# A change to a kernel

A Trainium2 kernel in Tile. Each change is traced through the code before it is run; then its result is given, and at the end why.

## The inputs

From the reference program:

~~~python
D_MODEL = 1024
BATCH = 1
SEQ = 512
DEPTH = 2
DEC_BATCH = 8
DEC_SEQ = 8
PAST_LEN = 4096
PAGE_SIZE = 128
N_MIXERS = 2
N_A = (DEPTH + 1) // 2
N_B = DEPTH // 2
A_WIDTH = 2 * D_MODEL
A_CONV = 3
B_WIDTH = 2 * D_MODEL
B_CONV = 4
B_HEADS = 4
B_DK = B_WIDTH // B_HEADS
B_DV = B_WIDTH // B_HEADS
B_CHUNK = 64
RMS_EPS = 1e-6
LN_EPS = 1e-5
kernel_name = "hybrid_shortconv_mlstm_step"
_drawn_inputs = setup_inputs
def setup_inputs(seed: int = 0) -> dict:
    key = jax.random.key(seed)
    ks = jax.random.split(key, 24)
    f32 = jnp.float32
    def nrm(k, shape, scale):
        return jax.random.normal(k, shape, f32) * scale
    ig_bias = nrm(ks[19], (N_B, B_HEADS), 0.1)
    fg_bias = jnp.linspace(3.0, 6.0, B_HEADS, dtype=f32)[None, :] + nrm(ks[20], (N_B, B_HEADS), 0.01)
    return {
        'x_prompt': nrm(ks[0], (BATCH, SEQ, D_MODEL), 1.0),
        'x_sample': nrm(ks[1], (DEC_BATCH, DEC_SEQ, D_MODEL), 1.0),
        'state_conv_a': nrm(ks[2], (N_A, DEC_BATCH, A_CONV - 1, A_WIDTH), 1.0),
        'state_conv_b': nrm(ks[3], (N_B, DEC_BATCH, B_CONV - 1, B_WIDTH), 1.0),
        'state_C': nrm(ks[4], (N_B, DEC_BATCH, B_HEADS, B_DK, B_DV), B_DK ** -0.5),
        'state_n': nrm(ks[5], (N_B, DEC_BATCH, B_HEADS, B_DK), B_DK ** -0.5),
        'state_m': nrm(ks[6], (N_B, DEC_BATCH, B_HEADS), 1.0),
        'norm_w': 1.0 + nrm(ks[7], (DEPTH, D_MODEL), 0.02),
        'final_norm_w': 1.0 + nrm(ks[8], (D_MODEL,), 0.02),
        'a_w_in': nrm(ks[9], (N_A, D_MODEL, 4 * A_WIDTH), D_MODEL ** -0.5),
        'a_conv_w': nrm(ks[10], (N_A, A_CONV, A_WIDTH), A_CONV ** -0.5),
        'a_w_out': nrm(ks[11], (N_A, A_WIDTH, D_MODEL), A_WIDTH ** -0.5),
        'b_w_in': nrm(ks[12], (N_B, D_MODEL, 2 * B_WIDTH), D_MODEL ** -0.5),
        'b_conv_w': nrm(ks[13], (N_B, B_CONV, B_WIDTH), B_CONV ** -0.5),
        'b_conv_b': nrm(ks[14], (N_B, B_WIDTH), 0.02),
        'b_w_q': nrm(ks[15], (N_B, B_WIDTH, B_HEADS * B_DK), B_WIDTH ** -0.5),
        'b_w_k': nrm(ks[16], (N_B, B_WIDTH, B_HEADS * B_DK), B_WIDTH ** -0.5),
        'b_w_v': nrm(ks[17], (N_B, B_WIDTH, B_HEADS * B_DV), B_WIDTH ** -0.5),
        'b_w_if': nrm(ks[18], (N_B, 3 * B_WIDTH, 2 * B_HEADS), (3 * B_WIDTH) ** -0.5),
        'b_b_if': jnp.concatenate([ig_bias, fg_bias], axis=-1),
        'b_skip': 1.0 + nrm(ks[21], (N_B, B_WIDTH), 0.02),
        'b_onorm_w': 1.0 + nrm(ks[22], (N_B, B_WIDTH), 0.02),
        'b_w_out': nrm(ks[23], (N_B, B_WIDTH, D_MODEL), B_WIDTH ** -0.5),
    }
def setup_inputs(seed=0):
    import zlib
    import numpy as np
    out = dict(_drawn_inputs(seed))
    spreads = {}
    factors = {}
    for name, (base, spread) in spreads.items():
        noise = np.random.default_rng([zlib.crc32(name.encode()), seed]).standard_normal(out[name].shape)
        drawn = base * np.exp(spread * noise) if base else spread * noise
        out[name] = __import__('jax').numpy.asarray(drawn.astype(out[name].dtype))
    for name, factor in factors.items():
        out[name] = (out[name] * factor).astype(out[name].dtype)
    return out
~~~

## The kernel

This version passes the check below. Parts that the changes do not touch are left out, as marked.

~~~python
from collections import deque
from contextlib import ExitStack, nullcontext
import numpy as np
import concourse.bass as bass
from concourse import mybir
F32 = mybir.dt.float32
F32R = mybir.dt.float32r
BF16 = mybir.dt.bfloat16
AF = mybir.ActivationFunctionType
ALU = mybir.AluOpType
PSUM = bass.MemoryType.PSUM
DRAM = bass.MemoryType.DRAM
P = 128
D = 1024
W = 2048
KD = D // P
NW = W // P
NH = 4
NP = 512
NS = 64
NT = NP + NS
BIG = 2.0 ** 100
KSCALE = 512.0 ** -0.5
HALVES = ((0, 256, 256), (256, 576, 512))
COLS = {}
# ... lines 26 to 31 left out
NCOL = _n
CST = {}
# ... lines 34 to 38 left out
NCST = _n
N_SLOT = 70
HT = NT // 2
PACE = 6.9
NSQ = 4
# ... lines 44 to 46 left out
LAG = 6
AHEAD = 2
FH = 2
SECOND = tuple(range(2, 16))
FI = 1
EARLY = 6.9
NEARLY = 5
SLOTS = {}
WARM = 28
KEEP = 3
def trunk(tc, io):
    nc = tc.nc
    ctx = ExitStack()
    with ctx:
        act = ctx.enter_context(tc.tile_pool(name="act", bufs=N_SLOT))
        wpool = ctx.enter_context(tc.tile_pool(name="wpool", bufs=2))
        const = ctx.enter_context(tc.tile_pool(name="const", bufs=1))
        small = ctx.enter_context(tc.tile_pool(name="small", bufs=2))
        accs = [None, None]
        bank_tag = ["blk"]
        def accumulators(name, blocks=None):
            for i in (1,) if blocks is None else (1, 0):
                if accs[i] is not None:
                    accs[i][0].close()
                    accs[i] = None
            for i in (0, 1) if blocks else (1,):
                stack = ctx.enter_context(ExitStack())
                accs[i] = stack, stack.enter_context(tc.tile_pool(name=f"{name}{i}", bufs=4, space=PSUM))
        loads = {}
        def load_buffers(tag, name, bufs=None):
            for t in ("C", "raw") if tag == "raw" else ("C",):
                if t in loads:
                    loads.pop(t)[0].close()
            stack = ctx.enter_context(ExitStack())
            loads[tag] = stack, stack.enter_context(tc.tile_pool(name=name, bufs=1)), bufs
        def load_tile(name, tag):
            uid[0] += 1
            return loads[tag][1].tile([P, 2, 512], F32, name=f"{name}{uid[0]}", tag=tag, bufs=loads[tag][2])
        dram = ctx.enter_context(tc.tile_pool(name="dram", bufs=1, space=DRAM))
        uid = [0]
        layer0 = [False]
        def X(n=NT, name="x"):
            uid[0] += 1
            if layer0[0]:
                return loads["C"][1].tile([P, n], F32, name=f"{name}{uid[0]}", tag="X", bufs=7)
            if name == "pu":
                return T(n, name=name)
            return loads["C"][1].tile([P, n], F32, name=f"{name}{uid[0]}", tag=name, bufs=3 if name == "ws" else 1)
        def T(n=NT, dt=F32, name="t"):
            uid[0] += 1
            SLOTS[f"{name}{uid[0]}"] = n
            return act.tile([P, n], dt, name=f"{name}{uid[0]}", tag="T")
        def R(n=NT, name="r"):
            return T(n, F32R, name)
        def mm(name="mm"):
            uid[0] += 1
            return accs[1][1].tile([P, 1024], F32, name=f"{name}{uid[0]}", tag="mm", bufs=2)
        def block(name="blk"):
            uid[0] += 1
            return accs[0][1].tile([P, 512], F32, name=f"{name}{uid[0]}", tag="blk", bufs=4)[:, 0:HT]
        def bank(name="b"):
            uid[0] += 1
            return accs[bank_tag[0] == "b1"][1].tile([P, 512], F32, name=f"{name}{uid[0]}", tag=bank_tag[0], bufs=4)
        def S(shape, dt=F32, name="s", bufs=2):
            uid[0] += 1
            return small.tile(shape, dt, name=f"{name}{uid[0]}", tag=name, bufs=bufs)
        def flat(acc, n=NT):
            return acc[:, 256:256 + n]
# ... lines 115 to 118 left out
        cols = const.tile([P, NCOL], F32, name="cols")
        cst = const.tile([P, NCST], F32, name="cst")
        g16 = const.tile([16, 42], F32, name="g16")
        def col(name, i=0):
            return cols[:, COLS[name] + i:COLS[name] + i + 1]
        def c(name, a=0, b=None):
            o, n = CST[name]
            return cst[:, o + a:o + (n if b is None else b)]
        last_hi, last_act = [], [None]
        def split(src, scale=None, n=NT):
            hi, lo = R(n, "hi"), R(n, "lo")
            if scale is None:
                nc.scalar.copy(hi, src)
                nc.vector.tensor_tensor(lo, src, hi.bitcast(F32), ALU.subtract)
            else:
                last_hi[:] = [nc.scalar.activation(hi, src, AF.Copy, scale=scale).ins]
                nc.vector.scalar_tensor_tensor(lo, src, scale, hi.bitcast(F32), ALU.mult, ALU.subtract)
            return hi, lo
        latest = [None]
        def later_load(**kw):
            with tc.issue_after(latest[0]):
                load(**kw)
        work = deque()
        def run(n=1):
            for _ in range(min(n, len(work))):
                work.popleft()()
        slow = deque()
        def drip():
            if slow:
                slow.popleft()()
        stream = deque()
        clock = [0.0, None]
        def tick(us):
            if clock[1] is not None:
                clock[0] += us
                while stream and clock[0] >= clock[1]:
                    clock[0] -= clock[1]
                    stream.popleft()[1]()
                    if len(stream) == 32 - NEARLY:
                        clock[1] = PACE
        def weight_tile():
            return load_tile("wr", "raw").rearrange("p a (k x) -> p (a k) x", x=P)
        def split_weights(raw, i, keep=False):
            if keep:
                hi, lo = [R(512, n).rearrange("p (k x) -> p k x", x=P) for n in ("kh", "kl")]
            else:
                uid[0] += 1
                hi = wpool.tile([P, 4, P], F32R, name=f"wh{uid[0]}", tag="hi", bufs=4)
                lo = wpool.tile([P, 4, P], F32R, name=f"wl{uid[0]}", tag="lo", bufs=4)
            last_act[0] = nc.scalar.copy(hi, raw[:, 4 * i:4 * i + 4, :]).ins
            nc.vector.tensor_tensor(lo, raw[:, 4 * i:4 * i + 4, :], hi.bitcast(F32), ALU.subtract)
            return hi, lo
        def raw_weights(chunk):
            raw = weight_tile()
            latest[0] = load(out=raw, in_=io["wts"][chunk]).ins
            return raw
        def weights(chunk, keep=False, raw=None):
            if raw is None:
                raw = raw_weights(chunk)
            return [split_weights(raw, i, keep) for i in range(2)]
        def step(acc, w, xs, k, first, last, parts=HALVES):
            hi, lo = w[k // 4]
            xh, xl = xs[k]
            for p, (a, x) in enumerate(((hi, xh), (hi, xl), (lo, xh))):
                for i, j, o in parts:
                    nc.tensor.matmul(acc[:, o:o + j - i], a[:, k % 4, :], x[:, i:j], start=(first and k == 0 and p == 0),
                                     stop=(last and k == 7 and p == 2))
        def products(acc, w, xs, first, last, pops=(), parts=HALVES, hook=None):
            fence = nullcontext
            for k in range(8):
                if hook and hook[0] == k:
                    ins = hook[1]()
                    fence = lambda: tc.issue_after(ins)
                with fence():
                    step(acc, w, xs, k, first, last, parts)
                if k in pops:
                    run()
                tick(0.735 if len(parts) == 2 else 0.36)
        def gemm(chunk0, nchunk, xs, pops=()):
            acc = mm("acc")
            for c_ in range(nchunk):
                products(acc, weights(chunk0 + c_), xs[8 * c_:8 * c_ + 8], c_ == 0, c_ == nchunk - 1, pops)
            return acc
        def parts_of(src):
            uid[0] += 1
            n = src.shape[1]
            hi, lo = [wpool.tile([P, n, P], F32R, name=f"w{t[0]}{uid[0]}", tag=t if n == 4 else t[0] + "x",
                                 bufs=4 if n == 4 else 2) for t in ("hi", "lo")]
            last_act[0] = nc.scalar.copy(hi, src).ins
            nc.vector.tensor_tensor(lo, src, hi.bitcast(F32), ALU.subtract)
            return hi, lo
        def mixed(xa, xb):
            a, b = T(name="fa"), T(name="fb")
            nc.vector.tensor_tensor(a[:, 0:HT], xa[:, 0:HT], xa[:, HT:NT], ALU.subtract)
            nc.vector.tensor_tensor(a[:, HT:NT], xb[:, HT:NT], a[:, 0:HT], ALU.add)
            nc.vector.tensor_tensor(b[:, 0:HT], xa[:, HT:NT], xb[:, HT:NT], ALU.subtract)
            nc.vector.tensor_tensor(b[:, HT:NT], xb[:, 0:HT], a[:, HT:NT], ALU.subtract)
            return split(a), split(b)
        def blocks_of(a, b, b11, xb):
            (ah, al), (bh, bl), (xh, xl) = a, b, xb
            f, g = slice(0, HT), slice(HT, NT)
            return {"t1": (ah[:, f], al[:, f]), "t2": (ah[:, g], al[:, g]), "t3": (bh[:, f], bl[:, f]),
                    "t4": (bh[:, g], bl[:, g]), "b11": b11, "b21": (xh[:, f], xl[:, f]), "b22": (xh[:, g], xl[:, g])}
        def forms(xa, xb):
            a, b = mixed(xa, xb)
            o = R(name="hl")
            nc.scalar.copy(o[:, 0:HT], xa[:, 0:HT])
            nc.vector.tensor_tensor(o[:, HT:NT], xa[:, 0:HT], o[:, 0:HT].bitcast(F32), ALU.subtract)
            return blocks_of(a, b, (o[:, 0:HT], o[:, HT:NT]), split(xb))
        ahead_of = {}
        def block_sums(r1, r2, n):
            a11, a12, a21, a22 = [r[:, i:n:2, :] for r in (r1, r2) for i in range(2)]
            s1, s2 = ([X(512, name="ws").rearrange("p (k x) -> p k x", x=P) for _ in range(2)] if n == 8 else
                      X(512, name="ws").rearrange("p (s k x) -> s p k x", s=2, x=P))
            nc.vector.tensor_tensor(s1, a21, a22, ALU.add)
            nc.vector.tensor_tensor(s2, s1, a11, ALU.add)
            return a11, a12, a21, a22, s1, s2
# ... lines 236 to 255 left out
        def block_pair(c1, c2, fs, xs, out1, out2, add, mid=None, then=None, pops=0, groups=None,
# ... lines 257 to 265 left out
            def product(bank_, block_, form, start):
                ws = [parts_of(g[block_]) for g in groups]
                for n, (w, g) in enumerate(zip(ws, fs)):
                    for j, forms_ in enumerate(g):
                        hi, lo = forms_[form]
                        for i, (a, x) in enumerate(((w[0], hi), (w[0], lo), (w[1], hi))):
                            nc.tensor.matmul(bank_, a[:, j, :], x, start=(start and n + j + i == 0),
                                             stop=(n == len(groups) - 1 and j == len(g) - 1 and i == 2), skip_group_check=True)
            def add_up(out, block_):
                for g in groups:
                    tt(g[out], g[out], g[block_], ALU.add)
# ... lines 277 to 291 left out
            product(bx, a12, "b21", False)
            if not layer0[0]:
                add_up(a21, a11)
            run(pops)
            if pops:
                drip()
            product(by, a21, "t3", False)
            if xs is None or add:
                nc.scalar.copy(p, by)
            else:
# ... lines 302 to 306 left out
            run(pops)
            mid = list(mid or ())
            for go in mid[0:2]:
                go()
# ... lines 311 to 313 left out
            if add:
# ... lines 315 to 320 left out
                return
            if xs is None:
                tt(o22, p, m5, ALU.subtract)
                nc.scalar.copy(o11, bx)
# ... lines 325 to 343 left out
        def mark(w, x):
            for b in [block("mark") for _ in range(4)]:
                nc.tensor.matmul(b, w, x, start=True, stop=True)
        def plain(ba, bb, chunk, xs, start, w=()):
            w = w or weights(chunk)
            n = 4 * len(w)
            for k in range(n):
                (hi, lo), (xh, xl) = w[k // 4], xs[k]
                for i, (a, x) in enumerate(((hi, xh), (hi, xl), (lo, xh))):
                    for b, t in ((ba, 0), (bb, HT)):
                        nc.tensor.matmul(b, a[:, k % 4, :], x[:, t:t + HT], start=bool(start) and k == 0 and i == 0,
# ... lines 355 to 359 left out
        def gemm_pair(c1, c2, fs, xs, out1, out2, mid=None, then=None, pops=0):
            if (c1, c2) not in ahead_of:
                block_weights(c1, c2)
            block_pair(c1, c2, fs, xs, out1, out2, False, mid, then, pops)
        def gemm_first(c1, c2, fs, xs, out1, out2, mid, then):
            mid = [go() for go in mid]
            for c_, o in ((c1, out1), (c2, out2)):
                ba, bb = block(), block()
                plain(ba, bb, c_ + 1, xs, True)
                nc.scalar.copy(o[:, 0:HT], ba)
                nc.scalar.copy(o[:, HT:NT], bb)
            work.extend([lambda: None, *mid])
            block_pair(c1, c2, fs[0:4], None, out1, out2, True, then=then, pops=1)
        def sumsq(ssq, x, first, eng=nc.vector):
            if first:
                nc.scalar.activation(ssq, x, AF.Square)
            else:
                q = T(name="sq")
                nc.scalar.activation(q, x, AF.Square)
                eng.tensor_tensor(ssq, ssq, q, ALU.add)
        last_diag, last_sum = [], []
        def rms_columns(ssq, b, fast=False):
            n = ssq[0].shape[1] // b
            sums = bank("sums")[0:b, 0:n]
            for j, t in enumerate(ssq):
                for i in range(n):
                    last_sum[:] = [nc.tensor.matmul(sums[:, i:i + 1], t[:, b * i:b * i + b], c("ones", 0, 1), start=(i + j == 0),
                                                    stop=(i == n - 1 and j == len(ssq) - 1), skip_group_check=True).ins]
            m = S([P, 4], name="ms")[0:b, 0:n]
            nc.vector.tensor_scalar(m, sums, 1.0 / D, 1e-6, ALU.mult, ALU.add)
            r = S([P, 4], name="rs")[0:b, 0:n]
            if fast:
                nc.scalar.activation(r, sums, AF.Abs_reciprocal_sqrt, bias=col("eps")[0:b, :], scale=1.0 / D)
                t = S([P, 4], name="ts")[0:b, 0:n]
                nc.vector.scalar_tensor_tensor(t, r, -0.5, m, ALU.mult, ALU.mult)
# ... lines 395 to 399 left out
        def rms_spread(r):
            b, n = r.shape
            diag = T(b * n, name="diag")[0:b, :].rearrange("p (i t) -> p i t", t=b)
            acc = bank("rms")[:, 0:b * n]
            for i in range(n):
                last_diag[:] = [nc.vector.tensor_scalar(diag[:, i, :], ident[0:b, 0:b], r[:, i:i + 1], None, ALU.mult).ins]
                last_sum[:] = [nc.tensor.matmul(acc[:, b * i:b * i + b], c("ones")[0:b, :], diag[:, i, :],
                                                start=True, stop=True).ins]
            return acc
        def conv_steps(cv, u, ext, taps):
            n = len(taps)
            h = n - 1
            cs = cv[:, NP:NT].rearrange("p (b t) -> p b t", t=8)
            def first():
                nc.scalar.activation(cv, u, AF.Copy, scale=taps[h])
                nc.vector.tensor_copy(ext[:, :, h:h + 8], u[:, NP:NT].rearrange("p (b t) -> p b t", t=8))
            def tap(s):
                nc.vector.scalar_tensor_tensor(cv[:, s:NP], u[:, 0:NP - s], taps[h - s], cv[:, s:NP],
                                               ALU.mult, ALU.add)
                nc.vector.scalar_tensor_tensor(cs, ext[:, :, h - s:h - s + 8], taps[h - s], cs, ALU.mult, ALU.add)
            return [first] + [lambda s=s: tap(s) for s in range(1, n)]
        def conv(*args):
            for go in conv_steps(*args):
                go()
        load(out=cols, in_=io["cols"])
        half_ = const.tile([P, 8], F32, name="half")
        nc.gpsimd.memset(half_, -0.5)
        warm = const.tile([P, 256], BF16, name="warm")
        nc.vector.memset(warm, 0.0)
        def warm_up(n):
            b = bank("warm")
            for _ in range(n):
                ins = nc.tensor.matmul(b[:, 0:256], warm[:, 0:128], warm, start=True, stop=True).ins
            return ins
        accumulators("acc0", True)
        load_buffers("raw", "raw0", 4)
# ... lines 436 to 441 left out
        for k in range(KD):
            x = T(name="x")
            latest[0] = load(out=x, in_=io["xT"][k]).ins
            xs.append(x)
            if k in (0, 3):
                for c_ in range(2):
                    i = 4 * (k // 3)
                    latest[0] = load(out=raw01[c_][:, i:i + 4, :], in_=io["wts"][c_][:, i:i + 4, :]).ins
        acc01 = [mm("acc") for _ in range(2)]
        for k in range(KD):
            h1.append(split(xs[k], col("norm0", k)))
            if k in (0, 3):
                with tc.issue_after(last_hi[0]):
                    for c_ in range(2):
                        w01[c_].append(split_weights(raw01[c_], k // 3, True))
# ... lines 457 to 466 left out
        def raw_product(acc, w=None):
            if w is not None:
                products(acc, w, h1, True, True)
            raws.append(T(name="raw"))
            return nc.scalar.copy(raws[-1], flat(acc)).ins
        fs = []
        def first_blocks(j):
            for x, i in ((xs[2 * j], 2 * j), (xs[2 * j + 1], 2 * j + 1)):
                nc.vector.tensor_scalar(x, x, col("norm0", i), None, ALU.mult)
            b11 = [x[:, 0:HT] for x in h1[2 * j]]
            fs.append(blocks_of(*mixed(xs[2 * j], xs[2 * j + 1]), b11, h1[2 * j + 1]))
        raw_product(acc01[0])
        with tc.issue_after(raw_product(acc01[1])):
            w3 = weights(3)
            for k in range(NSQ, KD):
# ... lines 482 to 492 left out
        cpa = const.tile([P, NW, 2], F32, name="cpa")
# ... lines 494 to 496 left out
        for f in range(NW):
# ... lines 498 to 502 left out
            def gated(u=u, c_=cx[0], x=cx[1]):
                nc.vector.tensor_tensor(c_, c_, rb2, ALU.mult)
                nc.vector.tensor_tensor(u, x, c_, ALU.mult)
            def saved(u=u, cv=cv, f=f):
                nc.gpsimd.tensor_copy(cpa[:, f, :], u[:, NP - 2:NP])
                nc.vector.tensor_tensor(cv, cv, rb, ALU.mult)
# ... lines 509 to 512 left out
            if second:
                block_weights(4 * f + 2, 4 * f + 3)
            zb = [raw_weights(4 * f + i) for i in (2, 3)] if f and not second else None
            if f + 1 < NW:
                cx = [T(name="cx") if f < 11 else X(name="cx") for _ in range(2)]
            if f == 0:
# ... lines 519 to 525 left out
                mark(h1[0][0][:, 0:P], h1[0][0][:, 0:HT])
            elif f + 1 < NW:
                block_pair(4 * f + 4, 4 * f + 5, fs, None, *cx, False, pops=1)
            run(len(work))
            if 0 < f < NW - 2:
                block_weights(4 * f + 8, 4 * f + 9)
            def product(i):
                if f == 0:
                    return raws[i]
                acc = mm("acc")
                products(acc, weights(4 * f + i, raw=zb[i - 2]), h1, True, True)
                return flat(acc)
# ... lines 538 to 554 left out
        x1s = dram.tile([KD, P, NT], F32, name="x1s")
# ... lines 556 to 565 left out
        cpb = const.tile([P, NW, 3], F32, name="cpb")
        xcs = dram.tile([NW, P, NT], F32, name="xcs")
# ... lines 568 to 578 left out
        for f in range(NW):
# ... lines 580 to 595 left out
            if f >= 8:
                xm.append(split(u))
            elif f % 2:
                fm.append(forms(us[f - 1], u))
            cv = []
            def begin(f=f, u=u, ext_f=ext_f, cv=cv):
                cv.append(T(name="xc"))
                cv.extend(conv_steps(cv[0], u, ext_f, [col(f"cb{j}", f) for j in range(4)]))
                cv[1]()
            def end(f=f, u=u, ext=ext, cv=cv):
                nc.gpsimd.tensor_copy(cpb[:, f, :], u[:, NP - 3:NP])
                nc.scalar.activation(cv[0], cv[0], AF.Silu, bias=col("cbias", f))
                store_act(out=xcs[f], in_=cv[0])
                if f % 4 == 3:
                    store(out=io["exb_out"][f // 4], in_=ext)
                if f == NW - 1:
                    store(out=io["cpb_out"], in_=cpb)
# ... lines 613 to 619 left out
        def gates(group, tiles):
            w = S([P, P], name="wif")
            later_load(out=w, in_=io["wif"][group])
            for a, b, _ in HALVES:
                g = bank("g")
                for j in range(4):
                    nc.tensor.matmul(g[32 * j:32 * j + 32, 0:b - a], w[:, 32 * j:32 * j + 32], tiles[j][:, a:b],
                                     start=True, stop=True)
                if (a, group) == (0, 0) or (b, group) == (NT, 0):
                    nc.vector.tensor_copy(gacc[:, a:b], g[:, 0:b - a])
                else:
                    nc.vector.tensor_tensor(gacc[:, a:b], g[:, 0:b - a], gacc[:, a:b], ALU.add)
        def spread(t, dup, copy=nc.gpsimd.tensor_copy):
            for u in range(2):
                copy(
                    dup[:, 128 * u:128 * u + 128].rearrange("p (g s t) -> p g s t", g=4, s=4),
                    t[:, NP + 32 * u:NP + 32 * u + 32].rearrange("p (g t) -> p g t", t=8)
                    .unsqueeze(2).broadcast_to([P, 4, 4, 8]))
        def by_token(t, dup, scale, prompt, sample):
            pa, pb = bank("ta"), bank("tb")
            for it in range(4):
                nc.tensor.transpose(pa[:, 128 * it:128 * it + 128], t[:, 128 * it:128 * it + 128], ident)
            for u in range(2):
                nc.tensor.transpose(pb[:, 128 * u:128 * u + 128], dup[:, 128 * u:128 * u + 128], ident)
            ta, tb = T(512, name="ta"), T(256, name="tb")
            nc.scalar.activation(ta, pa, AF.Copy, scale=scale)
            nc.vector.tensor_scalar(tb, pb[:, 0:256], scale, None, ALU.mult)
            store_act(out=prompt, in_=ta.rearrange("p (i d) -> p i d", d=128))
            store(out=sample, in_=tb.rearrange("p (u d) -> p u d", d=128))
        vps = [dram.tile([P, 4, 512], F32, name=f"vps{h}") for h in range(NH)]
        kps = [dram.tile([4, P, 512], F32, name=f"kps{h}") for h in range(NH)]
        vss = [dram.tile([P, 2, 512], F32, name=f"vss{h}") for h in range(NH)]
        kss = [dram.tile([P, 2, 512], F32, name=f"kss{h}") for h in range(NH)]
# ... lines 653 to 656 left out
        def later_tile(f):
            x = T(name="x")
            later_load(out=x, in_=xcs[f])
            return x
        def mixed_load(j):
            xa, xb = later_tile(2 * j), later_tile(2 * j + 1)
            return lambda: fc.append(forms(xa, xb))
        def mixed_blocks(j):
            mixed_load(j)()
        def tokens(h, dt, v):
            dup = T(256, name="dup")
            spread(v, dup)
            s = slice(128 * dt, 128 * dt + 128)
            work.append(lambda: by_token(v, dup, 1.0, vps[h][:, :, s], vss[h][:, :, s]))
        for h in range(NH):
            vt = []
            for dt in (0, 2):
                f = 4 * h + dt
                pair = [T(name="v") for _ in range(2)]
                gemm_pair(96 + 2 * f, 98 + 2 * f, fm, xm, *pair, mid=[lambda j=j: mixed_blocks(j) for j in range(4)] if f == NW - 2 else None,
                          then=(100 + 2 * f, 102 + 2 * f) if f < NW - 2 else (176, 178))
                for i, v in enumerate(pair):
                    vt.append(v)
                    tokens(h, dt + i, v)
                if 4 <= f < 12:
                    work.extend(lambda f=8 + f - 4 + i: xc.append(split(later_tile(f))) for i in range(2))
            work.append(lambda h=h, vt=vt: gates(h, vt))
        assert not slow
        Sc, qcs = {}, {}
        FAR = (3, 0, 1)
        far = {h: [dram.tile([P, 512], F32, name=f"far{h}{i}") for i in range(3)] for h in FAR}
        nst = const.tile([P, NH, 2, 4, 4], F32, name="nst")
        def query_norm(st, dt, q):
            if dt == 0:
                st["qn"] = S([P, P], name="qn", bufs=3)
                nc.gpsimd.memset(st["qn"], 0.0)
            t = S([P, 64], name="qm")
            v = [a.rearrange("p (u g t) -> p u g t", u=2, t=8) for a in (q[:, NP:NT], t)]
            o = st["qn"].rearrange("p (g x) -> p g x", x=32)
            nc.gpsimd.tensor_tensor(v[1], v[0], nst[:, st["h"], :, dt, :].unsqueeze(3).broadcast_to([P, 2, 4, 8]), ALU.mult)
            for u in range(2):
                d = o[:, :, 8 * u:8 * u + 8]
                if dt:
                    nc.gpsimd.tensor_tensor(d, d, v[1][:, u], ALU.add)
                else:
                    nc.gpsimd.tensor_copy(d, v[1][:, u])
        later_load(out=nst.rearrange("p h u d g -> p (h u d g)"), in_=io["nst"])
        def unit(h, u, dt):
            uid[0] += 1
            halves = []
            for i in range(2):
                t = load_tile("c", "C")
                later_load(out=t, in_=io["cs"][(h * 2 + u) * 4 + dt][:, 2 * i:2 * i + 2])
                halves.append(t)
            return halves
        def query_state(st, ct, i):
            u, dt = divmod(i, 4)
            if i == 0:
                st["q"] = bank("qa")
            for g in (2, 3, 0, 1):
                nc.tensor.matmul(st["q"][32 * g:32 * g + 32, :],
                                 st["qp"][dt // 2][:, dt % 2, 128 * u + 32 * g:128 * u + 32 * g + 32],
                                 ct[g // 2][:, g % 2, :], start=(i == 0), stop=(i == 7))
            if i == 7:
                pn = bank("qn")
                nc.tensor.matmul(pn[:, 0:1], st["qn"], c("ones", 0, 1), start=True, stop=True)
                qc = T(513, name="qc")
                nc.scalar.copy(qc[:, 0:512], st["q"])
                nc.vector.tensor_copy(qc[:, 512:513], pn[:, 0:1])
                qcs[st["h"]] = qc
        def scores(st, dt):
            if dt == 0:
                st["s"] = [bank("s") for _ in range(3)]
            sb = st["s"]
            kh, kl = split(st["kt"][dt][:, 0:NP], n=NP)
            qh, ql = split(st["qt"][dt][:, 0:NP], n=NP)
            for p, (a, b) in enumerate(((kh, qh), (kh, ql), (kl, qh))):
                ends = dict(start=(dt == 0 and p == 0), stop=(dt == 3 and p == 2))
                nc.tensor.matmul(sb[0], a[:, 0:128], b[:, 0:512], **ends)
                nc.tensor.matmul(sb[1][:, 0:384], a[:, 128:256], b[:, 128:512], **ends)
                nc.tensor.matmul(sb[2][:, 0:256], a[:, 256:384], b[:, 256:512], **ends)
                nc.tensor.matmul(sb[1][:, 384:512], a[:, 384:512], b[:, 384:512], start=False, stop=ends["stop"],
                                 skip_group_check=True)
        def sample_scores(st, u):
            sb = st["s"]
            for dt in range(4):
                nc.tensor.matmul(sb[2][:, 256 + 128 * u:384 + 128 * u],
                                 st["kd"][dt // 2][:, 256 * (dt % 2) + 128 * u:256 * (dt % 2) + 128 * u + 128],
                                 st["qp"][dt // 2][:, dt % 2, 128 * u:128 * u + 128], start=(dt == 0), stop=(dt == 3))
            if u == 1:
                ss = [T(512, name="S") for _ in range(3)]
                nc.scalar.activation(ss[0], sb[0], AF.Copy, scale=KSCALE)
                nc.vector.tensor_scalar(ss[1], sb[1], KSCALE, None, ALU.mult)
                nc.scalar.activation(ss[2], sb[2], AF.Copy, scale=KSCALE)
                if st["h"] in far:
                    for t, d in zip(ss, far[st["h"]]):
                        store(out=d, in_=t)
                else:
                    Sc[st["h"]] = ss
        def second_norm(ms):
            for m in ms:
                nc.vector.scalar_tensor_tensor(xs[m], xs[m], col("norm1", m), rb, ALU.mult, ALU.mult)
                h2.append(split(xs[m]))
        h2 = []
        met = [(h, i) for h in FAR for i in range(8)]
        waiting = []
        def meet(h, i):
            query_state(heads[h], waiting.pop(), i)
            n = met.index((h, i)) + 1
            if n < len(met):
                waiting.append(unit(met[n][0], *divmod(met[n][1], 4)))
        heads = [dict(h=h, kt=[], qt=[], kd=[], qp=[]) for h in range(NH)]
        order = [4 * h + dt for h in (3, 0, 1, 2) for dt in range(4)]
        for h in (3, 0, 1, 2):
            st = heads[h]
            for dt in range(4):
                f = 4 * h + dt
                k, q = T(name="k"), T(name="q")
                def next_stage():
                    for m in range(KD):
                        x = T(name="x")
                        load(out=x, in_=x1s[m])
                        xs.append(x)
                    run(len(work))
                    second_norm(range(KD))
                if (h, dt) == (2, 3):
                    xs = []
                then = next(((128 + 4 * g, 130 + 4 * g, True) for i, g in enumerate(order) if i and order[i - 1] == f), None)
                if (h, dt) == (3, 0):
                    gemm_first(128 + 4 * f, 130 + 4 * f, fc, xc, k, q, [lambda j=j: mixed_load(j) for j in (4, 5)], then)
# ... lines 787 to 821 left out
        def z_tile(pops=()):
            f = sum(len(x) for x in zs.values())
            acc = gemm(192 + f, 1, h2, pops)
            z = T(name="z")
            if table:
                silu(z, flat(acc))
            else:
                nc.scalar.copy(z, flat(acc))
            zs[f // 4].append(z)
        table, last_silu, raw_z = [], [], []
        def silu(out, src):
            with tc.issue_after(table[0]):
                last_silu[:] = [nc.scalar.activation(out, src, AF.Silu).ins]
        def silu_table():
            with tc.issue_after(last_exp[0].ins):
                table.append(nc.scalar.preload_act_table_set("silu_and_others").ins)
            raw_z.extend(t for h in range(NH) for t in zs[h])
        keep = T(name="keep")
        load(out=keep[0:16, :], in_=io["keep"])
        G = {}
        def bt(ap):
            return ap.rearrange("p (b t) -> p b t", t=8)
        def gt(ap):
            return ap.rearrange("p (g t) -> p g t", t=8)
# ... lines 846 to 850 left out
        Rs, Rp, pick = R(name="Rs"), R(128, name="Rp"), const.tile([48, 16], F32R, name="pick")
# ... lines 852 to 855 left out
        def gate_rows():
# ... lines 857 to 873 left out
            for b in range(8):
                s = slice(NP + 8 * b, NP + 8 * b + 8)
                nc.vector.tensor_tensor_scan(M[:, s], lf[:, s], ig[:, s], g16[:, 2 + b:3 + b], ALU.add, ALU.max)
            store(out=io["m_out"], in_=M)
# ... lines 878 to 889 left out
            for u in range(2):
                tok = slice(32 * u, 32 * u + 32)
                def perm(row):
                    return bs[row:row + 16, 0:128].rearrange("p (g x) -> p g x", x=32)[:, :, 8 * u:8 * u + 8]
                def dupd(row):
                    return bs[row:row + 16, 128 + 128 * u:256 + 128 * u].rearrange("p (g s t) -> p g s t", g=4, s=4)
# ... lines 896 to 927 left out
        def decay_scores(h, t):
            eye = masks[:, 0:128]
            def onehot(r):
                return pick[:, r:r + 1].broadcast_to([48, P])
# ... lines 932 to 939 left out
            if t == 2:
                for u in range(2):
                    s = slice(256 + 128 * u, 384 + 128 * u)
                    nc.tensor.matmul(d[:, s], eye, masks[:, s], start=True, stop=False)
                    nc.tensor.matmul(d[:, s], onehot(4 * h), Rp[0:48, :], start=False, stop=True)
                    last_exp[:] = [nc.scalar.activation(e[:, s], d[:, s], AF.Exp, bias=G["s"][:, 1 + u, 4 * h:4 * h + 1])]
            if h not in Sc:
                Sc[h] = fetched.pop(("S", h))
            nc.vector.tensor_tensor(Sc[h][t], Sc[h][t], e, ALU.mult)
        seln = const.tile([P, 4], F32R, name="seln")
        with tc.issue_after(last_q):
            nc.scalar.copy(seln, c("seln"))
        def stack(src, scale, lows, out):
            hi = R(512, "sth")[:, 0:src.shape[1]]
            if scale is not None:
                nc.scalar.activation(src, src, AF.Copy, scale=scale)
            nc.scalar.copy(hi, src)
            nc.vector.scalar_tensor_tensor(out, hi.bitcast(F32), lows, src, ALU.mult, ALU.add)
        fetched = {}
        def fetch(name, *srcs, n=512):
            fetched[name] = []
            for src in srcs:
                t = T(n, name="ld")
                load(out=t, in_=src)
                fetched[name].append(t)
        def fetch_values(h):
            fetch(("v", h), *[vps[h][:, jt, :] for jt in range(4)])
        def fetch_stack(h):
            fetch(("vs", h), *[vss[h][:, u, :] for u in range(2)])
        def value_stack(h):
            st = heads[h]
            st["vst"] = []
            for raw in fetched.pop(("vs", h)):
                o = R(514, "vst")
                stack(raw, None, c("v_low"), o[:, 0:512])
                nc.scalar.copy(o[:, 512:514], c("v_one"))
                st["vst"].append(o)
        def key_stack(h, u):
            st = heads[h]
            raw, = fetched.pop(("ks", h, u))
            o = R(512, "kst")
            stack(raw, G["s"][:, 1 + u, 32 + 4 * h:33 + 4 * h], c("k_low"), o)
            pn = bank("pn")
            for dt in range(4):
                nc.tensor.matmul(pn[:, 4 * dt:4 * dt + 4], o[:, 128 * dt:128 * dt + 128], seln, start=True, stop=True)
            t = S([P, 4, 4], name="ns")
            nc.gpsimd.tensor_tensor(t, nst[:, h, u], G["dec"][:, 8 * h + 4 * u:8 * h + 4 * u + 4].unsqueeze(1)
                                    .broadcast_to([P, 4, 4]), ALU.mult)
            nc.vector.tensor_tensor(nst[:, h, u], pn[:, 0:16].rearrange("p (d g) -> p d g", g=4), t, ALU.add)
            st[u] = o
        ORDER = (2, 0, 1, 3)
        units = [(h, u, dt) for h in ORDER for u in range(2) for dt in range(4)]
        held = {}
        behind = []
        def load_unit(n):
            if n < len(units):
                h, u, dt = units[n]
                held[n] = []
                for i in range(2):
                    uid[0] += 1
                    t = load_tile("c", "C")
                    later_load(out=t, in_=io["cs"][(h * 2 + u) * 4 + dt][:, 2 * i:2 * i + 2])
                    held[n].append(t)
        def store_unit(after=None):
            while behind:
                n, cts = behind.pop(0)
                h, u, dt = units[n]
                for i, t in enumerate(cts):
                    ins = store(out=io["cs_out"][(h * 2 + u) * 4 + dt][:, 2 * i:2 * i + 2], in_=t).ins
                    if after is not None:
                        tc.add_manual_dep(ins, after.name, mybir.DependencyInfo(mybir.DependencyClass.NoSync,
                                                                                mybir.DependencyReason.DATA))
        def update(n):
            h, u, dt = units[n]
            st = heads[h]
            if "vst" not in st:
                value_stack(h)
            if u not in st:
                key_stack(h, u)
            m = n // 4 + 1
            j = (ORDER[m // 2], m % 2) if m < 8 else None
            if dt == 0 and j:
                fetch(("ks", *j), kss[j[0]][:, j[1], :])
                if j[1] == 0 and "vst" not in heads[j[0]] and ("vs", j[0]) not in fetched:
                    fetch_stack(j[0])
            if dt == 3 and j:
                key_stack(*j)
            cts = held.pop(n)
            if h == 2:
                query_state(st, cts, 4 * u + dt)
            load_unit(n + 1)
            kst, vst, dec = st[u], st["vst"][u], G["dec"]
            o = 8 * h + 4 * u
            rs = [bank("r") for _ in range(4)]
            for r in rs:
                nc.vector.memset(r[:, 0:1], 0.0)
            for g in (3, 2, 1, 0):
                s = slice(32 * g, 32 * g + 32)
                nc.tensor.matmul(rs[g], kst[s, 128 * dt:128 * dt + 128], vst[s, 0:512], start=True, stop=True)
            for g in (3, 2, 1, 0):
                ct = cts[g // 2][:, g % 2, :]
                ins = nc.vector.scalar_tensor_tensor(ct, ct, dec[:, o + g:o + g + 1], rs[g], ALU.mult, ALU.add).ins
                if g == 3:
                    store_unit(ins)
            behind.append((n, cts))
            if n == len(units) - 1:
                store_unit()
        stream.extend((units[n][0], lambda n=n: update(n)) for n in range(len(units)))
        def finish(h):
            while any(x[0] == h for x in stream):
                stream.popleft()[1]()
        def prep_values(h, jt):
            t = fetched[("v", h)][jt]
            a, b = R(514, "vh"), R(512, "vl")
            nc.scalar.copy(a[:, 0:512], t)
            nc.scalar.copy(a[:, 512:514], c("ones", 0, 2))
            nc.vector.tensor_tensor(b, t, a[:, 0:512].bitcast(F32), ALU.subtract)
            heads[h].setdefault("v", []).append((a, b))
        def prep_scores(h, t):
            st = heads[h]
            if t < 3:
                n = (512, 512, 256)[t]
                st.setdefault("p", []).append(split(Sc[h][t][:, 0:n], n=n))
            else:
                st["pst"] = R(256, "pst")
                stack(Sc[h][2][:, 256:512], None, c("k_low"), st["pst"])
        def preps(h):
            work.extend(lambda jt=jt: prep_values(h, jt) for jt in range(4))
            work.extend(lambda t=t: prep_scores(h, t) for t in range(4))
            work.append(lambda: "vst" in heads[h] or value_stack(h))
        def weighted_keys(h, dt):
            t, = fetched.pop(("k", h, dt))
            hi, lo = R(512, "hi"), R(512, "lo")
            for i in range(4):
                s, w = slice(128 * i, 128 * i + 128), G["cols"][:, 64 + 4 * h + 81 * i:65 + 4 * h + 81 * i]
                nc.scalar.activation(hi[:, s], t[:, s], AF.Copy, scale=w)
                nc.vector.scalar_tensor_tensor(lo[:, s], t[:, s], w, hi[:, s].bitcast(F32), ALU.mult, ALU.subtract)
            heads[h][("kw", dt)] = hi, lo
        def wide(acc, w3, vs, first, last):
            (wh, wl), (vh, vl) = w3, vs
            for p, (w, b) in enumerate(((wh, vh), (wl, vh), (wh, vl))):
                n = 258 if p < 2 else 256
                ends = dict(start=(first and p == 0), stop=(last and p == 2))
                nc.tensor.matmul(acc[:, 256:512], w, b[:, 0:256], **ends)
                nc.tensor.matmul(acc[:, 512:512 + n], w, b[:, 256:256 + n], skip_group_check=True, **ends)
        def numerators(h, it):
            st = heads[h]
            nums = st.setdefault("nums", [])
            acc = mm("num")
            for jt in range(it + 1):
                t, o = ((0, 0), (1, 0), (2, 0), (1, 384))[jt]
                o += 128 * (it - jt)
                wide(acc, [x[:, o:o + 128] for x in st["p"][t]], st["v"][jt], jt == 0, jt == it)
                tick(0.7)
            t = T(514, name="num")
            nc.scalar.copy(t, flat(acc, 514))
            nums.append(t)
        def sample_numerators(h):
            st = heads[h]
            qc = qcs[h]
            if "vst" not in st:
                value_stack(h)
            nc.vector.tensor_scalar(qc, qc, G["s"][:, 0, 64 + 4 * h:65 + 4 * h], None, ALU.mult)
            acc = mm("num")
            for u in range(2):
                w, v = st["pst"][:, 128 * u:128 * u + 128], st["vst"][u]
                nc.tensor.matmul(acc[:, 256:512], w, v[:, 0:256], start=(u == 0), stop=(u == 1))
                nc.tensor.matmul(acc[:, 512:770], w, v[:, 256:514], start=(u == 0), stop=(u == 1))
            nc.vector.tensor_tensor(qc, flat(acc, 513), qc, ALU.add)
            st["nums"].append(qc)
        def head_norm(h):
            nums = heads[h]["nums"]
# ... lines 1112 to 1162 left out
        def split_out(f):
            y2[f] = split(y2[f])
        def final_state(h, dt):
            st = heads[h]
            acc = mm("cp")
            for jt in range(4):
                wide(acc, [x[:, 128 * jt:128 * jt + 128] for x in st[("kw", dt)]], st["v"][jt], jt == 0, jt == 3)
                tick(0.7)
            t = T(514, name="cp")
            nc.scalar.copy(t, flat(acc, 514))
            store_act(out=io["cp_out"][4 * h + dt], in_=t)
        def fetch_keys(h, dt):
            fetch(("k", h, dt), kps[h][dt])
        x2 = []
        def fetch_x(m):
            fetch(("x1", m), x1s[m], n=NT)
        def first_half(m, pops=()):
            if m + 1 < KD:
                fetch_x(m + 1)
            x, = fetched.pop(("x1", m))
            acc = mm("acc")
            products(acc, weights(208 + 2 * m), y2[0:8], True, True, pops)
            nc.vector.tensor_tensor(x, flat(acc), x, ALU.add)
            x2.append(x)
        with tc.issue_after(last_q):
            nc.scalar.preload_act_table_set("natural_log_exp_and_others")
        run(len(work))
# ... lines 1190 to 1197 left out
        st = heads[2]
# ... lines 1199 to 1211 left out
        def decays(h):
            work.extend(lambda t=t: decay_scores(h, t) for t in range(3))
# ... lines 1214 to 1220 left out
        for h in range(NH):
# ... lines 1222 to 1232 left out
            if h in (0, 3):
                sample_numerators(h)
                head_norm(h)
            if h < 3 and "vst" not in heads[h + 1] and ("vs", h + 1) not in fetched:
                fetch_stack(h + 1)
            if h == 0:
# ... lines 1239 to 1274 left out
            if h == 2:
                work.append(lambda: "vst" in heads[3] or value_stack(3))
                work.extend(lambda f=f: split_out(f) for f in range(8, 12))
                fetch_x(0)
# ... lines 1279 to 1287 left out
        run(len(work))
        with tc.issue_after(last_silu[0]):
            nc.scalar.preload_act_table_set("abs_reciprocal_sqrt_and_small")
        cuts = [slice(0, 320), slice(320, NT)]
        ssq = T(name="ssq")
        sq = [None, None]
        def second_half(m, w, parts, hook=None):
            acc = mm("acc")
            products(acc, w, y2[8:16], True, True, parts=[(cuts[i].start, cuts[i].stop, 512 * i) for i in parts],
                     hook=hook)
            for i in parts:
                x = x2[m][:, cuts[i]]
                n = x.shape[1]
                nc.vector.tensor_tensor(x, acc[:, 512 * i:512 * i + n], x, ALU.add)
                sq[i] = ssq[:, cuts[i]] if m == 0 else T(n, name="sq")
                nc.scalar.activation(sq[i], x, AF.Square)
                if 0 < m < KD - 1:
                    nc.vector.tensor_tensor(ssq[:, cuts[i]], ssq[:, cuts[i]], sq[i], ALU.add)
        spread = [None, None]
        def columns(i):
            spread[i] = rms_columns([ssq[:, cuts[i]], sq[i]], (80, 128)[i], True)
            return last_sum[0]
        def row(i):
            spread[i] = rms_spread(spread[i])
            return last_sum[0]
# ... lines 1313 to 1326 left out
        def ahead(m):
            while len(wk) < min(m + AHEAD, KD):
                wk.append(weights(209 + 2 * len(wk), keep=len(wk) >= KD - KEEP))
            return wk[m]
# ... lines 1331 to 1335 left out
        for i in range(KEEP):
            with tc.issue_after(last_sum[0]) if i else nullcontext():
                second_half(KD - KEEP + i, wk[KD - KEEP + i], (1,), hook={0: (H0, lambda: columns(0)), 1: (H1, lambda: row(0))}.get(i))
            if i == 1:
                final(0)
        columns(1)
        with tc.issue_after(last_sum[0]):
            warm_up(WARM2)
        row(1)
# ... lines 1345 to 1348 left out
    def put(name, a):
        o, n = CST[name]
        cst[:, o:o + n] = a
# ... lines 1352 to 1377 left out
def _chunks(w):
    k, m = w.shape
    return w.reshape(k // D, KD, P, m // P, P).transpose(3, 0, 2, 1, 4)
def _arrays(a):
# ... lines 1382 to 1387 left out
    wts = np.concatenate([t.reshape(-1, P, KD, P) for t in (
        ain, _chunks(f["a_w_out"][0]), bin_[:NW], _chunks(f["b_w_v"][0]), kq, bin_[NW:], _chunks(f["b_w_out"][0]))], 0)
    blk = [c for c in range(8, 64) if c % 4 < 2 or c // 4 in SECOND]
    wts[blk] = wts[blk][:, :, [0, 2, 4, 6, 1, 3, 5, 7]]
    cols = np.zeros((P, NCOL), np.float32)
    def put(name, v):
        v = v.reshape(-1, P).T
        cols[:, COLS[name]:COLS[name] + v.shape[1]] = v
# ... lines 1396 to 1406 left out
    def ext(st):
        n = st.shape[1]
        e = np.zeros((4, P, 4, 8, 8 + n), np.float32)
        e[..., :n] = st.reshape(8, n, 4, 4, P).transpose(2, 4, 3, 0, 1)
        return e.reshape(4, P, -1)
# ... lines 1412 to 1422 left out
    ns = f["state_n"][0].reshape(2, 4, 4, 4, P).transpose(4, 2, 0, 3, 1)
# ... lines 1424 to 1428 left out
_OUTS = {
# ... lines 1430 to 1432 left out
def _results(r):
# ... lines 1434 to 1436 left out
    C = r["cs_out"].reshape(4, 2, 4, P, 4, 512).transpose(1, 4, 0, 2, 3, 5).reshape(8, NH, 512, 512)
# ... lines 1438 to 1448 left out
def kernel(**inputs):
# ... lines 1450 to 1455 left out
    for n, a in arrays.items():
        args[n] = nc.dram_tensor(n, a.shape, mybir.dt.from_np(a.dtype), kind="ExternalInput").ap()
    for n, s in _OUTS.items():
        args[n] = nc.dram_tensor(n, s, F32, kind="ExternalOutput").ap()
    with tile.TileContext(nc, schedule_with_timeline_sim=True) as tc:
        trunk(tc, args)
    r = run_bass_kernel_spmd(nc, [arrays], core_ids=[0])
    return _results(r.results[0])
~~~

## The check

Each version is built for the chip and then run in the instruction-level simulator with its race detector on. The run must end, and the outputs must be finite and agree with the reference within bounds. A version can fail by a data race, a semaphore race, a deadlock, NaN or inf, wrong values, a read of memory that it has not written, or a refusal by the build. The simulator fills memory that was never written with NaN and refuses most reads of bytes that still belong to an earlier tile. Tile gives a tile its slot at its first write; tiles of one tag take their slots in the order in which the code first writes them, while other ready work may be reordered; a deadlock over slots is found when the kernel is built.

## Change 1, to the kernel above

~~~diff
--- before.py
+++ after.py
@@ -1031,15 +1031,20 @@
             kst, vst, dec = st[u], st["vst"][u], G["dec"]
             o = 8 * h + 4 * u
             rs = [bank("r") for _ in range(4)]
+            held_by = None
             for r in rs:
-                nc.vector.memset(r[:, 0:1], 0.0)
-            for g in (3, 2, 1, 0):
-                s = slice(32 * g, 32 * g + 32)
-                nc.tensor.matmul(rs[g], kst[s, 128 * dt:128 * dt + 128], vst[s, 0:512], start=True, stop=True)
-            for g in (3, 2, 1, 0):
+                with tc.issue_after(held_by) if held_by is not None else nullcontext():
+                    held_by = nc.vector.memset(r[:, 0:1], 0.0).ins
+            with tc.high_priority():
+                for g, r in enumerate(rs):
+                    s = slice(32 * g, 32 * g + 32)
+                    mul = nc.tensor.matmul(r, kst[s, 128 * dt:128 * dt + 128], vst[s, 0:512], start=True, stop=True).ins
+                    tc.add_manual_dep(mul, held_by.name, mybir.DependencyInfo(mybir.DependencyClass.Sync,
+                                                                              mybir.DependencyReason.DATA))
+            for g in range(4):
                 ct = cts[g // 2][:, g % 2, :]
                 ins = nc.vector.scalar_tensor_tensor(ct, ct, dec[:, o + g:o + g + 1], rs[g], ALU.mult, ALU.add).ins
-                if g == 3:
+                if g == 0:
                     store_unit(ins)
             behind.append((n, cts))
             if n == len(units) - 1:
~~~

### Trace

1. The single hunk lies in `update(n)`.
 - `held_by = None` is new. Each memset of `r[:, 0:1]` after the first sits under `tc.issue_after(held_by)`.
 - The four state matmuls move under `tc.high_priority()`, now run in order g = 0..3, and each gains `add_manual_dep(mul, held_by.name, ... Sync ...)`.
 - The four `scalar_tensor_tensor` updates run 0..3 instead of 3..0.
 - `store_unit(ins)` moves from g == 3 to g == 0.
 - Touched: the PSUM tag used by `bank()`, the state tiles `cts`, and `kst`, `vst`. Shapes, flags and column indices are unchanged.

2. Does the pairing of group and bank survive? `for g, r in enumerate(rs)` gives r = rs[g], with s = 32g..32g+32. The update reads `rs[g]`, `cts[g // 2][:, g % 2, :]` and `dec[:, o + g:...]`. For g = 0 these are rs[0], cts[0][:,0], dec o; for g = 3, rs[3], cts[1][:,1], dec o+3. The pairing matches the earlier version, and each matmul has start and stop both true, so the numbers do not depend on the order.

3. Are the operands legal? Each matmul reads 32 partitions starting at 0, 32, 64 or 96 and writes 512 fp32 columns, 2048 bytes, one bank. The four row tiles go to four separate tiles, so two row tiles do not share a bank at the same time, which the Trainium skill's PSUM page requires. The memset writes a 4-byte dtype to PSUM from VectorE, which is legal.

4. Which way does the manual dependency point? The passing code calls `tc.add_manual_dep(ins, after.name, ...)` in `store_unit`, where `ins` is the store traced after `after`. The first argument therefore waits on the named one. In the change, `mul` waits on `held_by`. When the matmul loop runs, the memset loop has ended, so `held_by` is the memset of rs[3] for every g. All four matmuls, the one into rs[0] included, wait for the memset of rs[3]. The chained `issue_after` edges keep the memsets in order 0, 1, 2, 3.

5. What must the memset of rs[3] have? It is the first write of rs[3], hence the point at which that tile takes its slot. `bank()` allocates `[P, 512]` F32, one bank, with `tag=bank_tag[0], bufs=4`. Whichever value `bank_tag` holds, the tag has 4 slots. All four rs tiles must therefore hold slots at the same time before any of the four matmuls can run. No rs tile can be released earlier, since its only reader is its `scalar_tensor_tensor`, which reads what its matmul writes. The requirement is 4 of 4 slots, with nothing else live in the tag.

6. Is another tile of the tag live at that moment? First trip, n = 0: `ORDER = (2, 0, 1, 3)` gives `units[0]` = (2, 0, 0). Before rs is allocated, `if h == 2: query_state(st, cts, 4 * u + dt)` runs with i = 0. There `st["q"] = bank("qa")` is allocated and written by four matmuls with `start=(i == 0)`. It is one slot of the same tag. Its last accumulation is at `stop=(i == 7)`, and its reader is `nc.scalar.copy(qc[:, 0:512], st["q"])` under `if i == 7`. For h = 2, i = 4u + dt reaches 7 only at n = 7. The tile is thus live across the bodies of n = 0 to 6.

7. Slots at n = 0: q takes one, the memsets of rs[0], rs[1], rs[2] take the other three, total 4. The memset of rs[3] needs a fifth.
 - Releasing rs[0], rs[1] or rs[2] needs its update, which needs its matmul, which by step 4 needs the memset of rs[3].
 - Releasing q needs `query_state` at n = 7, which reads state tiles fetched by later `load_unit` calls. Its `pn = bank("qn")` also needs a slot behind the earlier rs tiles, since tiles of a tag are first written in code order.
 Both routes lead back to the memset of rs[3]. The cycle is memset rs[3] → slot → update rs[0] → matmul rs[0] → memset rs[3].

8. Could the version before the change have had the same cycle? There each matmul depended only on the memset of its own bank. With q live, rs[0..2] took three slots. The matmul into rs[0] was ready, its update followed, and its slot passed to rs[3]. The source order 3, 2, 1, 0 did not bind, because ready work may be reordered. `store_unit(ins)` tied only the stores to the g == 3 update. The three-slot case had a way forward, and the new Sync edge removes it.

9. Could omitted lines put q in another tag or pool? Both q and rs come from `bank()`. The lines after `st = heads[2]` and in the loop over h are partly left out, but a switch of `bank_tag` exactly between `query_state` and the rs list inside `update` is not possible: only `load_unit(n + 1)` and plain assignments lie between them, and those are printed. If q and rs[0] are in one tag at n = 0, step 7 holds.

10. Middle trip n = 4, (2, 1, 0): q is still live, so the same count of five arises. Last trip n = 31, (3, 1, 3): h is 3, no q from `update`, so four rs tiles can fit once the earlier banks drain. The cycle belongs to the first eight units, and n = 0 meets it first.

11. Does moving `store_unit` matter? At g == 0, `behind` holds unit n − 1, whose updates were traced in the previous call; data dependencies still order each store behind its update. At n = 0 the list is empty. The last unit is stored by the plain `store_unit()`. State loads reusing the "C" slots wait for those stores. This place closes.

12. Does `high_priority` create a hazard of data? It changes preference only; tracked dependencies on kst, vst and rs remain.

13. Weighing: values, operands, banks and stores hold. The new Sync edge asks for four rs slots at once while q holds one of four, on every schedule, starting at unit 0. The forecast is a deadlock over slots, found when the kernel is built.

Verdict before the run: it deadlocks (chance of passing: 4 in 100).

### Result

The version deadlocked.

~~~text
DeadlockException: Deadlock detected!
Tile c2288_16136 (needed by I-16137, InstDMACopy from kernel.py::140) is waiting for a slot of tag 'C' of pool 'states2' (bufs=6); all of that tag's slots are held by c2164_15445, c2166_15447, c2240_15877, c2242_15879, c2266_16021, c2268_16023.
Tile r2246_15884 (needed by I-15888, InstMemset from kernel.py::1037) is waiting for a slot of tag 'b1' of pool 'acc21' (bufs=4); all of that tag's slots are held by qa2238_15872, r2243_15881, r2244_15882, r2245_15883.
Tile ns2533_17402 (needed by I-17403, InstTensorTensor from kernel.py::986) is waiting for a slot of tag 'ns' of pool 'small' (bufs=2); all of that tag's slots are held by ns2328_16332, ns2438_16913.
Tile wh2412_16767 (needed by I-16769, InstTensorCopy from kernel.py::168) is waiting for a slot of tag 'hi' of pool 'wpool' (bufs=4); all of that tag's slots are held by wh2321_16289, wh2322_16293, wh2381_16621, wh2382_16625.
Tile wr2521_17334 (needed by I-17335, InstDMACopy from kernel.py::173) is waiting for a slot of tag 'raw' of pool 'raw2' (bufs=2); all of that tag's slots are held by wr2411_16765, wr2500_17231.
If the tiles on a line above must be live at the same time, raise bufs= for their tag or give some of them another tag.
  line 1465, in kernel: with tile.TileContext(nc, schedule_with_timeline_sim=True) as tc:
~~~

## Trying a fix

Steps 6 and 7 found this fault. In pool 'acc21', tag 'b1' (bufs=4) is full with qa2238, r2243, r2244 and r2245; r2246, first written by the memset at line 1037, is the fifth. Matmuls waiting on rs[3]'s memset release none. The other four lines of the message likely follow.

~~~diff
--- before.py
+++ after.py
@@ -1035,5 +1035,7 @@
             for r in rs:
                 with tc.issue_after(held_by) if held_by is not None else nullcontext():
-                    held_by = nc.vector.memset(r[:, 0:1], 0.0).ins
+                    ins = nc.vector.memset(r[:, 0:1], 0.0).ins
+                if r is not rs[3]:
+                    held_by = ins
             with tc.high_priority():
                 for g, r in enumerate(rs):
~~~

The matmuls now wait on the memset of rs[2], so three slots suffice beside the query tile. Update 0 then frees one for rs[3], whose own matmul keeps its tracked wait. Order, high priority and the memset chain stay. The risk is a second long-lived tile of the tag in left-out lines, since three free slots are needed where one sufficed before; none is seen in printed code, so a pass is likely. Chance of passing: 85 in 100.

The patched version passed the check.

The run confirms that the patched version builds and passes in the simulator; it was not run on a chip. The patch cures the fault for the check: with three r banks beside the query bank, the tag's four slots suffice. It gives up part of the change in every unit: the first three matmuls no longer wait for the memset of `rs[3]`. That no left-out line keeps a second tile of the tag live was a guess.

## Why change 1 failed

A tile keeps its slot until its last use. When the uses that would free the tiles of a group all wait for the first write of its last tile, the whole group, and whatever else stays live in the tag, must fit in `bufs` at once. The rule follows from how Tile gives out slots. Before the change each multiply needed only its own bank's memset, so the r banks could pass through three slots, or fewer, beside the query bank.

On a chip. The build stops while the instructions are being ordered, so no program exists and nothing reaches a chip.

On a chip. The build stops while the instructions are being ordered, so no program exists and nothing reaches a chip.

The trace in hindsight. The forecast was right, and steps 4 to 7 decided it. Step 10 is wrong where it says "The cycle belongs to the first eight units": at i = 7 the query bank's reader is traced in `query_state`, before the r banks of unit 7, so only units 0 to 6 keep that bank live across them, as step 6 says. The message settles step 9's doubt: the query bank and the r banks share a tag. The pass of the patched version, with the wait moved to the third memset, bears out the count, and agrees with step 8's view that `rs[3]` can take a slot freed by an earlier update.

To carry over. When a change makes every use that would free the tiles of a group of one tag wait for the last tile's first write, count the whole group plus any other tile of that tag that stays live across it, and compare the sum with bufs.
